# A change to a kernel

A Trainium2 kernel in raw Bass. Each change is traced through the code before it is run; then its result is given, and at the end why.

## The inputs

From the reference program:

~~~python
D_MODEL = 2048
BATCH = 1
SEQ = 512
DEPTH = 1
DEC_BATCH = 8
DEC_SEQ = 8
PAST_LEN = 4096
PAGE_SIZE = 128
POOL_WIDTH = D_MODEL // 2
POOL_WINDOWS = (2, 4, 8, 16)
POOL_GROUPS = len(POOL_WINDOWS)
POOL_GROUP_DIM = POOL_WIDTH // POOL_GROUPS
POOL_BUF = max(POOL_WINDOWS) - 1
LRU_WIDTH = D_MODEL
LRU_BLOCKS = 16
LRU_BLOCK_DIM = LRU_WIDTH // LRU_BLOCKS
CONV_WIDTH = 4
CONV_BUF = CONV_WIDTH - 1
LRU_C = 8.0
IN_COLS = 2 * POOL_WIDTH + 2 * LRU_WIDTH + 2 * D_MODEL
DEEPNORM_ALPHA = (2.0 * DEPTH) ** 0.25
DEEPNORM_BETA = (8.0 * DEPTH) ** -0.25
LN_EPS = 1e-5
kernel_name = "hybrid_pool_rglru_gated_merge_step"
_drawn_inputs = setup_inputs
def setup_inputs(seed: int = 0) -> dict:
    key = jax.random.key(seed)
    ks = jax.random.split(key, 24)
    nrm = lambda k, shape, s: jax.random.normal(k, shape, jnp.float32) * s
    a_base = jax.random.uniform(ks[14], (DEPTH, LRU_WIDTH), jnp.float32, 0.9, 0.999)
    sig = a_base ** (1.0 / LRU_C)
    lru_L = jnp.log(sig) - jnp.log1p(-sig)
    return {
        "x_prompt": nrm(ks[0], (BATCH, SEQ, D_MODEL), 1.0),
        "x_sample": nrm(ks[1], (DEC_BATCH, DEC_SEQ, D_MODEL), 1.0),
        "state_pool": nrm(ks[2], (DEPTH, DEC_BATCH, POOL_BUF, POOL_WIDTH), 1.0),
        "state_conv": nrm(ks[3], (DEPTH, DEC_BATCH, CONV_BUF, LRU_WIDTH), 1.0),
        "state_h": nrm(ks[4], (DEPTH, DEC_BATCH, LRU_WIDTH), 0.5),
        "w_in": nrm(ks[5], (DEPTH, D_MODEL, IN_COLS), D_MODEL ** -0.5),
        "b_merge": nrm(ks[6], (DEPTH, 2, D_MODEL), 0.02),
        "pool_w": nrm(ks[7], (DEPTH, POOL_GROUPS, POOL_GROUP_DIM, POOL_GROUP_DIM), POOL_GROUP_DIM ** -0.5),
        "pool_scale": 1.0 + nrm(ks[8], (DEPTH, POOL_WIDTH), 0.1),
        "conv_w": nrm(ks[9], (DEPTH, CONV_WIDTH, LRU_WIDTH), CONV_WIDTH ** -0.5),
        "conv_b": nrm(ks[10], (DEPTH, LRU_WIDTH), 0.02),
        "lru_wa": nrm(ks[11], (DEPTH, LRU_BLOCKS, LRU_BLOCK_DIM, LRU_BLOCK_DIM), LRU_BLOCK_DIM ** -0.5),
        "lru_ba": nrm(ks[12], (DEPTH, LRU_WIDTH), 0.02),
        "lru_wx": nrm(ks[13], (DEPTH, LRU_BLOCKS, LRU_BLOCK_DIM, LRU_BLOCK_DIM), LRU_BLOCK_DIM ** -0.5),
        "lru_bx": nrm(ks[15], (DEPTH, LRU_WIDTH), 0.02),
        "lru_L": lru_L,
        "w_proj_a": nrm(ks[16], (DEPTH, POOL_WIDTH, D_MODEL), DEEPNORM_BETA * POOL_WIDTH ** -0.5),
        "w_proj_b": nrm(ks[17], (DEPTH, LRU_WIDTH, D_MODEL), DEEPNORM_BETA * LRU_WIDTH ** -0.5),
        "w_out": nrm(ks[18], (DEPTH, D_MODEL, D_MODEL), DEEPNORM_BETA * D_MODEL ** -0.5),
        "ln_g": 1.0 + nrm(ks[19], (DEPTH, D_MODEL), 0.02),
        "ln_b": nrm(ks[20], (DEPTH, D_MODEL), 0.02),
    }
def setup_inputs(seed=0):
    import zlib
    import numpy as np
    out = dict(_drawn_inputs(seed))
    spreads = {}
    factors = {'b_merge': 8.0,
     'pool_scale': 7.027,
     'lru_ba': 8.0,
     'lru_bx': 7.555,
     'ln_g': 2.906,
     'ln_b': 2.87}
    for name, (base, spread) in spreads.items():
        noise = np.random.default_rng([zlib.crc32(name.encode()), seed]).standard_normal(out[name].shape)
        drawn = base * np.exp(spread * noise) if base else spread * noise
        out[name] = __import__('jax').numpy.asarray(drawn.astype(out[name].dtype))
    for name, factor in factors.items():
        out[name] = (out[name] * factor).astype(out[name].dtype)
    return out
~~~

## The kernel

This version passes the check below. Parts that the changes do not touch are left out, as marked.

~~~python
from contextlib import ExitStack
import concourse.bass as bass
from concourse import mybir
P = 128
F32 = mybir.dt.float32
F32R = mybir.dt.float32r
ALU = mybir.AluOpType
ACT = mybir.ActivationFunctionType
ds = bass.ds
INPUTS = ["x_prompt", "x_sample", "state_pool", "state_conv", "state_h", "w_in", "b_merge", "pool_w",
          "pool_scale", "conv_w", "conv_b", "lru_wa", "lru_ba", "lru_wx", "lru_bx", "lru_L",
          "w_proj_a", "w_proj_b", "w_out", "ln_g", "ln_b"]
def build(nc, a, host, out):
    SEQ, D = a["x_prompt"].shape[1:]
    NSEQ, NEW = a["x_sample"].shape[:2]
    HIST, PW = a["state_pool"].shape[2:]
    CH = a["state_conv"].shape[2]
    TAPS = CH + 1
    GROUPS = a["pool_w"].shape[1]
    GD = PW // GROUPS
    SAMP = NSEQ * NEW
    T = SEQ + SAMP
    TH = T // 2
    DT, PT_ = D // P, PW // P
    BLOCKS = a["lru_wa"].shape[1]
    CK = 4
    RING = 4
    WIDTHS = (2, 4, 8, 16)
    ALPHA = 2.0 ** 0.25
    EPS = 1e-5
    XT = SEQ // P
    PSEG, CSEG = HIST + NEW, CH + NEW
    PEXT = HIST + SEQ + NSEQ * PSEG
    CEXT = CH + SEQ + NSEQ * CSEG
    XE = CEXT - CH
    XEH = XE // 2
    SROWS = 1 + NSEQ
    PROWS, CROWS = HIST + SAMP, CH * SROWS
    COL_UA, COL_GA, COL_UB = 0, PW, 2 * PW
    COL_GB, COL_MA = COL_UB + D, COL_UB + 2 * D
    COL_MB = COL_MA + D
    PER_GATE, PER_POOL, PER_PROJA, PER_LRU, PER_PROJB, PER_OUT = 8, 16, 12, 8, 8, 8
    Q_GATE = 0
    Q_POOL = Q_GATE + DT // 2 * PER_GATE
    Q_PROJA = Q_POOL + GROUPS * PER_POOL
    Q_LRU = Q_PROJA + DT // 2 * PER_PROJA
    Q_PROJB = Q_LRU + BLOCKS * PER_LRU
    Q_OUT = Q_PROJB + DT // 2 * PER_PROJB
    Q_END = Q_OUT + DT // 2 * PER_OUT
    x_prompt = a["x_prompt"][0].rearrange("(t p) d -> t p d", p=P)
    x_sample = a["x_sample"].rearrange("b s d -> (b s) d")
    y_prompt = out[0][0].rearrange("(t p) d -> t p d", p=P)
    y_sample = out[1].rearrange("b s d -> (b s) d")
    w_in, w_pa, w_pb, w_out = a["w_in"][0], a["w_proj_a"][0], a["w_proj_b"][0], a["w_out"][0]
    gate_b_dram = nc.dram_tensor("gate_b_scratch", (DT, P, T), F32, kind="Internal").ap()
    part_a_dram = nc.dram_tensor("part_a_scratch", (DT, P, T), F32, kind="Internal").ap()
    DVE_TILES, POOL_TILES = (0, 1, 2, 4), (3,)
    ROW_STORES = NSEQ + 7
    STORES = 1 + XT + 1
    XBLOCKS = DT // CK
    X_BANKS = XBLOCKS * (XT + 1)
    SETUP_BANKS = X_BANKS + 5
    with ExitStack() as ctx:
        def sem(name):
            return ctx.enter_context(nc.semaphore(name))
        def alloc(stack, name, shape, dt=F32):
            return stack.enter_context(nc.sbuf_tensor(name, shape, dt))
        xh = alloc(ctx, "xh", [P, DT, T], F32R)
        xl = alloc(ctx, "xl", [P, DT, T], F32R)
        weight_raw = alloc(ctx, "weight_raw", [P, RING, CK, P])
        weight_hi = alloc(ctx, "weight_hi", [P, RING, CK, P], F32R)
        weight_lo = alloc(ctx, "weight_lo", [P, RING, CK, P], F32R)
        ident = alloc(ctx, "ident", [P, P])
# ... lines 74 to 85 left out
        CONV_W, CONV_B, LRU_BA, LRU_BX, LRU_L = 0, TAPS * DT, (TAPS + 1) * DT, (TAPS + 2) * DT, (TAPS + 3) * DT
# ... lines 87 to 108 left out
        with ExitStack() as s:
            z = alloc(s, "z", [P, XT + 1, D])
            gamma = alloc(s, "gamma", [P, D])
            beta = alloc(s, "beta", [P, D])
            out_sb = [alloc(s, f"out_sb{i}", [P, T]) for i in range(2)]
            stats = alloc(s, "stats", [P, XT + 1, DT, 6])
            moments = alloc(s, "moments", [P, XT + 1, 2])
            rstd = [alloc(s, f"rstd{i}", [P, XT + 1]) for i in range(4)]
        big = ctx.enter_context(nc.sbuf_tensor("big_region", [P, 2 * DT * T], F32))
        with ExitStack() as s:
            conv_x_hi = alloc(s, "conv_x_hi", [P, CEXT], F32R)
            conv_x_lo = alloc(s, "conv_x_lo", [P, CEXT], F32R)
# ... lines 121 to 143 left out
            alloc(s, "below_merged", [P, 876])
            merged = alloc(s, "merged", [P, T])
            rows_sb = alloc(s, "rows_sb", [P, 3, 4 * P])
        ps = ctx.enter_context(nc.psum_tensor("ps", [P, 8, 512], F32))
        def pair(i, n=TH):
            return ps[:, 2 * i:2 * i + 2, 0:n]
        def halves(ap):
            return ap.rearrange("p (h n) -> p h n", h=2)
        def f32(ap):
            return ap.bitcast(F32)
# ... lines 154 to 164 left out
        weight_hi_ready, weight_lo_ready, chunk_done = sem("weight_hi_ready"), sem("weight_lo_ready"), sem("chunk_done")
# ... lines 166 to 191 left out
        gated_ready, merge_ready, merged_hi, merged_lo = sem("gated_ready"), sem("merge_ready"), sem("merged_hi"), sem("merged_lo")
        rows_turned, rows_ready = sem("rows_turned"), sem("rows_ready")
        z_loaded, moments_ready, shift_ready = sem("z_loaded"), sem("moments_ready"), sem("shift_ready")
        pool_scaled, pool_normed = sem("pool_scaled"), sem("pool_normed")
        out_copied, out_turned, z_added, z_stats = sem("out_copied"), sem("out_turned"), sem("z_added"), sem("z_stats")
        norm_step, root_var, centred, normed = sem("norm_step"), sem("root_var"), sem("centred"), sem("normed")
        stored, rows_stored = sem("stored"), sem("rows_stored")
        block = ctx.enter_context(nc.Block())
        def wait(eng, s, value):
            if isinstance(value, int) and value <= 0:
                return
            eng.wait_ge(s, value)
        def rounds(i, per, q0):
            return i * (per // RING) + q0 // RING
# ... lines 206 to 210 left out
        TURNED_BEFORE = [9, 13, 17] + [X_BANKS] * (PER_GATE - 3)
        SPLIT_BEFORE = [5, 9, 13, 17] + [X_BANKS] * (PER_GATE - 4)
# ... lines 213 to 217 left out
                done = before[q]
                chunk(q)
        PROJB_FIRST = [(m, c) for m in range(2) for c in range(DT // CK - 1)] + [(m, DT // CK - 1) for m in range(2)]
        def store(eng, t):
            if t < XT:
                eng.dma_start(y_prompt[t], z[:, t]).then_inc(stored, 16)
            else:
                eng.dma_start(y_sample, z[0:SAMP, t]).then_inc(stored, 16)
        @block.sync
        def _(sync):
            def tile(w, m, r, j, base=0, rows=D, paired=0):
                w = w[:, base:base + min(w.shape[1] - base, D)].rearrange("k (m n) -> k m n", n=P)
                for k in range(j, j + rows // (CK * P)):
                    if paired and k % 2 and k + 1 < paired:
                        wait(sync, weight_lo_ready, r * RING + (k + 2 - RING))
                    elif not paired or k % 2 or k == 0:
                        wait(sync, weight_lo_ready, r * RING + (k + 1 - RING))
                    sync.dma_start(weight_raw[:, k % RING],
                                   w[(k - j) * CK * P:(k - j + 1) * CK * P, ds(m, 1), :].rearrange("(c p) o n -> p c (o n)", p=P))\
                        .then_inc(raw_landed[k % RING], 16)
            def load_x(c):
                cols = slice(c * CK * P, (c + 1) * CK * P)
                sync.dma_start(x_rows[:, 0:XT, cols], a["x_prompt"][0][:, cols].rearrange("(t p) d -> p t d", p=P)).then_inc(x_landed[c], 16)
                sync.dma_start(x_rows[0:SAMP, XT, cols], x_sample[:, cols]).then_inc(x_landed[c], 16)
            def load_chunk(q):
                c, m = divmod(q, 2)
                wait(sync, weight_lo_ready, q + 1 - RING)
                sync.dma_start(weight_raw[:, q % RING],
                               w_in[c * CK * P:(c + 1) * CK * P, COL_MB + m * P:COL_MB + (m + 1) * P].rearrange("(c p) n -> p c n", p=P))\
                    .then_inc(raw_landed[q % RING], 16)
            def gate(i):
                for m in range(2):
                    tile(w_in, i * 2 + m, rounds(i, PER_GATE, Q_GATE), 4 * m, COL_MB)
            load_x(0)
            for q in range(PER_GATE):
                load_chunk(q)
                if q in (0, 1, 3):
                    load_x(q // 2 + 1 + q % 2)
            sync.dma_start(conv_state[:, :], a["state_conv"][0].rearrange("b s d -> (b s) d")).then_inc(states_landed, 16)
            sync.dma_start(h_state[:, :], a["state_h"][0]).then_inc(states_landed, 16)
            sync.dma_start(pool_state[:, :], a["state_pool"][0].rearrange("b s d -> (b s) d")).then_inc(states_landed, 16)
            sync.dma_start(out[5][0][:, 0:HIST - NEW, :], a["state_pool"][0][:, NEW:, :]).then_inc(stored, 16)
            with sync.Fori(1, DT // 2) as i:
                gate(i)
            with sync.Fori(0, GROUPS) as g:
                for n, part in enumerate((COL_UA, COL_UA + P, COL_GA, COL_GA + P)):
                    tile(w_in, g * (GD // P), rounds(g, PER_POOL, Q_POOL), 4 * n, part)
            with sync.Fori(0, DT // 2) as i:
                for m in range(2):
                    tile(w_in, i * 2 + m, rounds(i, PER_PROJA, Q_PROJA), 4 * m, COL_MA, paired=PER_PROJA)
                for m in range(2):
                    tile(w_pa, i * 2 + m, rounds(i, PER_PROJA, Q_PROJA), 8 + 2 * m, rows=PW, paired=PER_PROJA)
            with sync.Fori(0, BLOCKS) as n:
                tile(w_in, n, rounds(n, PER_LRU, Q_LRU), 0, COL_UB)
                tile(w_in, n, rounds(n, PER_LRU, Q_LRU), 4, COL_GB)
            for j, (m, c) in enumerate(PROJB_FIRST):
                wait(sync, weight_lo_ready, Q_PROJB + j + 1 - RING)
                sync.dma_start(weight_raw[:, j % RING],
                               w_pb[c * CK * P:(c + 1) * CK * P, m * P:(m + 1) * P].rearrange("(c p) n -> p c n", p=P))\
                    .then_inc(raw_landed[j % RING], 16)
            for w, q0, first in ((w_pb, Q_PROJB, 1), (w_out, Q_OUT, 0)):
                with sync.Fori(first, DT // 2) as i:
                    for m in range(2):
                        tile(w, i * 2 + m, rounds(i, 8, q0), 4 * m)
            for n, t in enumerate(DVE_TILES):
                sync.wait_ge(normed, n + 1)
                store(sync, t)
            sync.wait_ge(stored, 16 * STORES)
            sync.wait_ge(rows_stored, 16 * ROW_STORES)
        @block.gpsimd
        def _(pool):
# ... lines 289 to 359 left out
            def merge_inputs(i):
                for m in range(2):
                    wait(pool, merge_ready, i * 2 + (m - 1))
                    pool.wait_ge(params_ready, 1)
                    pool.dma_start(gate_in[m][:, :], gate_b_dram[ds(i * 2 + m, 1)].rearrange("o p n -> (o p) n"))\
                        .then_inc(gate_loaded[m], 16)
                    pool.dma_start(part_in[m][:, :], part_a_dram[ds(i * 2 + m, 1)].rearrange("o p n -> (o p) n"))\
                        .then_inc(gate_loaded[m], 16)
# ... lines 368 to 373 left out
            for b in range(NSEQ):
                src = rows(0, b // per)[b % per * NEW * PT_:(b % per + 1) * NEW * PT_, :]
                pool.dma_start(pool_new[b].rearrange("s j p -> (s j) p"), src).then_inc(rows_stored, 16)
            pool.dma_start(out[2][0].rearrange("b s (j p) -> (b s j) p", p=P), rows(1, 0)[0:HIST * PT_, :]).then_inc(rows_stored, 16)
            pool.dma_start(out[4][0].rearrange("b (j p) -> (b j) p", p=P), rows(1, 1)[0:DT, :]).then_inc(rows_stored, 16)
            pool.dma_start(out[7][0].rearrange("b (j p) -> (b j) p", p=P), rows(1, 2)[0:NSEQ * DT, :]).then_inc(rows_stored, 16)
            pool.dma_start(out[3][0].rearrange("b s (j p) -> (b s j) p", p=P), rows(2, 3)[0:CH * DT, :]).then_inc(rows_stored, 16)
            conv_new = out[6][0].rearrange("b s (j p) -> (b s j) p", p=P)
            for c in range(3):
                pool.dma_start(conv_new[c * P:(c + 1) * P, :], rows(2, c)).then_inc(rows_stored, 16)
            with pool.Fori(2, DT // 2) as i:
                merge_inputs(i)
            pool.wait_ge(chunk_done, Q_OUT)
            for t in range(XT):
                pool.dma_start(z[:, t], x_prompt[t]).then_inc(z_loaded, 16)
            pool.dma_start(z[0:SAMP, XT], x_sample).then_inc(z_loaded, 16)
            pool.dma_start(gamma[:, :], a["ln_g"].partition_broadcast(P)).then_inc(z_loaded, 16)
            pool.dma_start(beta[:, :], a["ln_b"].partition_broadcast(P)).then_inc(z_loaded, 16)
            for n, t in enumerate(POOL_TILES):
                pool.wait_ge(centred, n + 1)
                pool.tensor_tensor(z[:, t], z[:, t], gamma[:, :], ALU.mult).then_inc(pool_scaled, 1)
                pool.wait_ge(pool_scaled, n + 1)
                pool.tensor_tensor(z[:, t], z[:, t], beta[:, :], ALU.add).then_inc(pool_normed, 1)
        @block.scalar
        def _(act):
            def split(r, j):
                act.wait_ge(raw_landed[j % RING], r * 16 + 16 * (j // RING + 1))
                wait(act, chunk_done, r * RING + (j + 1 - RING))
                act.activation(weight_hi[:, j % RING], weight_raw[:, j % RING], ACT.Copy).then_inc(weight_hi_ready, 1)
            def steps(r, per, tail, own, last=False):
                for j in range(per):
                    if not (last and j + 3 >= per):
                        split(r, j + 3)
                    tail(j)
                    own(j)
            act.dma_start(ident[:, :], host["identity"]).then_inc(ident_landed, 16)
            act.dma_start(counts[:, :], host["reciprocals"]).then_inc(consts_landed, 16)
            for row, name in ((CONV_W, "conv_w"), (CONV_B, "conv_b"), (LRU_BA, "lru_ba"), (LRU_BX, "lru_bx"), (LRU_L, "lru_L")):
                v = a[name].rearrange("o (n p) -> (o n) p", p=P) if len(a[name].shape) == 2 else \
                    a[name].rearrange("o k (n p) -> (o k n) p", p=P)
                act.dma_start(chan_rows[row:row + v.shape[0], :], v).then_inc(consts_landed, 16)
            act.dma_start(bias_rows[0:2 * DT, :], a["b_merge"].rearrange("o k (n p) -> (o k n) p", p=P)).then_inc(consts_landed, 16)
            act.dma_start(bias_rows[2 * DT:, :], a["pool_scale"].rearrange("o (n p) -> (o n) p", p=P)).then_inc(consts_landed, 16)
            def round_x(s):
                c, t, n = x_step(s)
                act.wait_ge(setup_turned, s + 1)
                act.activation(xh[:, CK * c:CK * c + CK, t * P:t * P + n],
                               setup_bank(s)[:, 0:CK * n].rearrange("p (k n) -> p k n", n=n), ACT.Copy).then_inc(setup_hi, 1)
            setup_order(round_x, lambda q: split(0, q), SPLIT_BEFORE)
            act.wait_ge(param_step, 1)
# ... lines 424 to 495 left out
                def own(j):
                    if j in (4, 8):
                        m = j // 4 - 1
                        act.wait_ge(chunk_done, r * RING + j)
                        wait(act, part_ready, i * 2 + (m - 1))
                        act.wait_ge(params_ready, 1)
                        act.activation(halves(ma_tanh[m][:, :]), pair(m), ACT.Tanh, bias=gate_col(0, i * 2 + m), scale=0.5)\
                            .then_inc(ma_tanh_ready, 1)
# ... lines 504 to 563 left out
            def merge_round(m):
                act.wait_ge(merge_ready, m + 1)
                act.wait_ge(params_ready, 1)
                act.activation(xh[:, ds(m, 1), :].rearrange("p o n -> p (o n)"), merged[:, :], ACT.Copy, scale=0.5).then_inc(merged_hi, 1)
            def merge_tail(i):
                return lambda j: merge_round(i * 2 + 1) if j == 1 else None
# ... lines 570 to 573 left out
            for b in range(3):
                act.activation(rows_sb[:, b], ps[:, 4 + b], ACT.Copy).then_inc(rows_ready, 1)
            with act.Fori(1, DT // 2) as i:
                proj_b(i, merge_tail(i - 1))
            def out_copy(i, m, r, j):
                act.wait_ge(chunk_done, r * RING + j)
                wait(act, out_turned, i * 2 + (m - 1))
                act.activation(halves(out_sb[m][:, :]), pair(m), ACT.Copy).then_inc(out_copied, 1)
            def out_tail(i, r):
                return lambda j: out_copy(i, 1, r, 0) if j == 0 else None
            def project(i, tail, last=False):
                r = rounds(i, PER_OUT, Q_OUT)
                steps(r, PER_OUT, tail, lambda j: out_copy(i, 0, r, 4) if j == 4 else None, last)
            project(0, merge_tail(DT // 2 - 1))
            with act.Fori(1, DT // 2 - 1) as i:
                project(i, out_tail(i - 1, rounds(i, PER_OUT, Q_OUT)))
            project(DT // 2 - 1, out_tail(DT // 2 - 2, rounds(DT // 2 - 1, PER_OUT, Q_OUT)), last=True)
            out_copy(DT // 2 - 1, 1, Q_END // RING, 0)
            act.wait_ge(norm_step, 2)
            act.activation(rstd[1][:, :], rstd[0][:, :], ACT.Sqrt).then_inc(root_var, 1)
            act.wait_ge(shift_ready, 1)
            for t in POOL_TILES:
                act.activation(z[:, t], z[:, t], ACT.Identity, bias=rstd[3][:, t:t + 1], scale=rstd[2][:, t:t + 1])\
                    .then_inc(centred, 1)
            for n, t in enumerate(POOL_TILES):
                act.wait_ge(pool_normed, n + 1)
                store(act, t)
        @block.vector
        def _(dve):
            def split(r, j):
                dve.wait_ge(weight_hi_ready, r * RING + (j + 1))
                dve.tensor_tensor(weight_lo[:, j % RING], weight_raw[:, j % RING], f32(weight_hi[:, j % RING]),
                                  ALU.subtract).then_inc(weight_lo_ready, 1)
            def steps(r, per, tail, own, last=False):
                for j in range(per):
                    if not (last and j + 3 >= per):
                        split(r, j + 3)
                    tail(j)
                    own(j)
            def rest_x(s):
# ... lines 614 to 616 left out
                dve.tensor_tensor(xl[:, CK * c:CK * c + CK, cols], setup_bank(s)[:, 0:CK * n].rearrange("p (k n) -> p k n", n=n),
                                  f32(xh[:, CK * c:CK * c + CK, cols]), ALU.subtract).then_inc(setup_taken, 1)
            setup_order(rest_x, lambda q: split(0, q), SPLIT_BEFORE)
            dve.wait_ge(setup_turned, X_BANKS + 1)
            src = setup_bank(X_BANKS)
            dve.tensor_copy(chan[:, :], src[:, 0:P])
            dve.tensor_scalar(bias_m[:, :], src[:, P:P + 2 * DT + PT_], 0.5, None, ALU.mult).then_inc(setup_taken, 1)
            count = 0
            def param(ins):
                nonlocal count
                count += 1
# ... lines 628 to 738 left out
            def lru_tail(n):
                X = slice(0, XE)
# ... lines 741 to 784 left out
                def own(j):
                    if j == 4:
                        dve.wait_ge(conv_ext_ready, n + 1)
                        dve.wait_ge(pads_zero, 3)
                        dve.tensor_scalar(conv_x[:, 0:XE], conv_ext[:, 0:XE], chan[:, ds(n + CONV_W, 1)], chan[:, ds(n + CONV_B, 1)],
                                          ALU.mult, ALU.add).then_inc(tap_done[0], 1)
                        for k in range(1, TAPS):
                            dve.wait_ge(tap_done[k - 1], n + 1)
                            dve.scalar_tensor_tensor(out=conv_x[:, 0:XE], in0=conv_ext[:, k:k + XE], scalar=chan[:, ds(n + (CONV_W + k * DT), 1)],
                                                     in1=conv_x[:, 0:XE], op0=ALU.mult, op1=ALU.add).then_inc(tap_done[k], 1)
                    if j == 6:
                        dve.wait_ge(conv_hi, n + 1)
                        dve.tensor_tensor(conv_x_lo[:, 0:XE], conv_x[:, 0:XE], f32(conv_x_hi[:, 0:XE]), ALU.subtract).then_inc(conv_lo, 1)
                        dve.wait_ge(small_hi_ready, n + 1)
                        dve.tensor_tensor(small_lo[:], small_raw[:], f32(small_hi[:]), ALU.subtract).then_inc(small_lo_ready, 1)
# ... lines 800 to 816 left out
            def merge_tail(i, r):
                def tail(j):
                    if j == 0:
                        merge(i, 1, r, 0)
                    if j == 1:
                        merge_rest(i * 2 + 1)
                return tail
            def proj_b(i, tail, merge_at=(4, 5)):
                r = rounds(i, PER_PROJB, Q_PROJB)
                def own(j):
                    if j == merge_at[0]:
                        merge(i, 0, r, j)
                    if j == merge_at[1]:
                        merge_rest(i * 2)
# ... lines 831 to 834 left out
            def residual(i, m):
                tile_ = i * 2 + m
                dve.wait_ge(z_loaded, 16 * (XT + 3))
                dve.wait_ge(out_turned, tile_ + 1)
                zp = z[:, 0:XT, ds(tile_ * P, P)]
                dve.scalar_tensor_tensor(out=zp, in0=zp, scalar=ALPHA, in1=ps[:, 4 + 2 * m].rearrange("p (t n) -> p t n", n=P),
                                         op0=ALU.mult, op1=ALU.add)
                zs = z[0:SAMP, XT, ds(tile_ * P, P)]
                dve.scalar_tensor_tensor(out=zs, in0=zs, scalar=ALPHA, in1=ps[0:SAMP, 5 + 2 * m, 0:P],
                                         op0=ALU.mult, op1=ALU.add).then_inc(z_added, 1)
            def statistics(i, m):
                tile_ = i * 2 + m
                dve.wait_ge(z_added, tile_ + 1)
                for t in range(XT + 1):
                    n = P if t < XT else SAMP
                    ins = dve.bn_stats(stats[0:n, t, ds(tile_, 1), :].rearrange("p o s -> p (o s)"), z[0:n, t, ds(tile_ * P, P)])
                ins.then_inc(z_stats, 1)
            def out_tail(i):
                def tail(j):
                    if j == 2:
                        residual(i, 1)
                    if j == 3:
                        statistics(i, 1)
                return tail
            def project(i, tail, last=False):
                def own(j):
                    if j == 6:
                        residual(i, 0)
                    if j == 7:
                        statistics(i, 0)
                steps(rounds(i, PER_OUT, Q_OUT), PER_OUT, tail, own, last)
            project(0, merge_tail(DT // 2 - 1, Q_OUT // RING))
            with dve.Fori(1, DT // 2 - 1) as i:
                project(i, out_tail(i - 1))
            project(DT // 2 - 1, out_tail(DT // 2 - 2), last=True)
            residual(DT // 2 - 1, 1)
            statistics(DT // 2 - 1, 1)
            dve.wait_ge(z_stats, DT)
            dve.memset(moments[:], 1.0).then_inc(norm_step, 1)
            dve.wait_ge(norm_step, 1)
            for t in range(XT + 1):
                n = P if t < XT else SAMP
                ins = dve.bn_aggr(moments[0:n, t, :], stats[0:n, t].rearrange("p m s -> p (m s)"))
            ins.then_inc(moments_ready, 1)
            dve.wait_ge(moments_ready, 1)
            mean, var = moments[:, :, 0], moments[:, :, 1]
            v, y, y2, t3 = (x[:, :] for x in (rstd[0], rstd[2], rstd[1], rstd[3]))
            dve.tensor_scalar(v, var, EPS, None, ALU.add).then_inc(norm_step, 1)
            dve.wait_ge(root_var, 1)
            norm = 2
            def link(ins):
                nonlocal norm
                norm += 1
                ins.then_inc(norm_step, 1)
                dve.wait_ge(norm_step, norm)
            link(dve.reciprocal(y, y2))
            link(dve.tensor_tensor(t3, y, y, ALU.mult))
            link(dve.tensor_tensor(t3, t3, v, ALU.mult))
            link(dve.tensor_scalar(t3, t3, -0.5, 1.5, ALU.mult, ALU.add))
            link(dve.tensor_tensor(y, y, t3, ALU.mult))
            dve.scalar_tensor_tensor(out=t3, in0=mean, scalar=-1.0, in1=y, op0=ALU.mult, op1=ALU.mult).then_inc(shift_ready, 1)
            for k, t in enumerate(DVE_TILES):
                n = P if t < XT else SAMP
                zt = z[0:n, t]
                link(dve.scalar_tensor_tensor(out=zt, in0=zt, scalar=moments[0:n, t, 0:1], in1=gamma[0:n, :],
                                              op0=ALU.subtract, op1=ALU.mult))
                dve.scalar_tensor_tensor(out=zt, in0=zt, scalar=rstd[2][0:n, t:t + 1], in1=beta[0:n, :],
                                         op0=ALU.mult, op1=ALU.add).then_inc(normed, 1)
        @block.tensor
        def _(pe):
            def products(out_halves, hi, lo, xs_h, xs_l, first, last):
                n = 0
                terms = ((hi, xs_h), (hi, xs_l), (lo, xs_h))
                for w, xs in terms:
                    for h in range(2):
                        ins = pe.matmul(out_halves[h], w, xs[h], start=first and n == 0, stop=last and n == 2)
                    n += 1
                return ins
            def chunk(r, j, p, rhs_h, rhs_l, k0, ks):
                pe.wait_ge(weight_lo_ready, r * RING + (j + 1))
                for c in range(CK):
                    k = k0 + c
                    ins = products([ps[:, 2 * p + h, 0:TH] for h in range(2)], weight_hi[:, j % RING, c, :], weight_lo[:, j % RING, c, :],
                                   [rhs_h[:, k, h * TH:(h + 1) * TH] for h in range(2)],
                                   [rhs_l[:, k, h * TH:(h + 1) * TH] for h in range(2)], k == 0, k == ks - 1)
                ins.then_inc(chunk_done, 1)
            def x_tile(r, j, p):
                for c in range(DT // CK):
# ... lines 923 to 1033 left out
            for b, src, first, c in tiles:
                ins = pe.transpose(ps[:, 4 + b, c * P:(c + 1) * P], src[:, first:first + P], ident[:, :])
            ins.then_inc(rows_turned, 1)
            with pe.Fori(1, DT // 2) as i:
                proj_b(i)
            def turn(i, m):
                pe.wait_ge(out_copied, i * 2 + (m + 1))
                pe.wait_ge(rows_ready, 3)
                wait(pe, z_added, i * 2 + (m - 1))
                for t in range(XT):
                    pe.transpose(ps[:, 4 + 2 * m, t * P:(t + 1) * P], out_sb[m][:, t * P:(t + 1) * P], ident[:, :])
                pe.transpose(ps[0:SAMP, 5 + 2 * m, 0:P], out_sb[m][:, SEQ:T], ident[:, :]).then_inc(out_turned, 1)
            def project(i, before):
                r = rounds(i, PER_OUT, Q_OUT)
                for m in range(2):
                    pe.wait_ge(merge_ready, DT - 1 + m)
                    wait(pe, out_copied, i * 2 + (m - 1))
                    for c in range(DT // CK):
                        pe.wait_ge(merged_lo, (c + 1) * CK)
                        chunk(r, 4 * m + c, m, xh, xl, c * CK, DT)
                        if c == 0 and (m or before is not None):
                            turn(*((i, 0) if m else (before, 1)))
            project(0, None)
            with pe.Fori(1, DT // 2) as i:
                project(i, i - 1)
            turn(DT // 2 - 1, 1)
def kernel(**inputs):
    import numpy as np
    import concourse.bacc as bacc
# ... lines 1063 to 1068 left out
    aps = {n: nc.dram_tensor(n, v.shape, mybir.dt.from_np(v.dtype), kind="ExternalInput").ap() for n, v in arrays.items()}
# ... lines 1070 to 1074 left out
    outs = [nc.dram_tensor(f"out_{i}", s, F32, kind="ExternalOutput").ap() for i, s in enumerate(shapes)]
# ... lines 1076 to 1079 left out
~~~

## The check

Each version is built for the chip and then run in the instruction-level simulator with its race detector on. The run must end, and the outputs must be finite and agree with the reference within bounds. A version can fail by a data race, a semaphore race, a deadlock, NaN or inf, wrong values, a read of memory that it has not written, or a refusal by the build. The simulator fills memory that was never written with NaN and refuses most reads of bytes that still belong to an earlier tile. The race detector takes semaphore waits and drains, with what follows from them, as order. Queue order serves between TensorE's matmuls and transposes, except in the row-tile case below; on another engine it does not order a compute instruction's write after an earlier compute instruction's read, whatever the distance. It also counts as data races, when nothing orders them, two engines on one PSUM bank and 32-partition quadrant, reads included; two matmuls from different row tiles of one tiling mode into one bank and quadrant; and two Pool instructions in which different Q7 cores both read or both write the same 16 partitions, the cores being counted from each operand's start partition. A wait on an engine's compute instruction covers its earlier compute instructions. Most reads of SBUF or PSUM bytes last written under another tensor's name are refused, padding included.

## Change 1, to the kernel above

~~~diff
--- before.py
+++ after.py
@@ -54,9 +54,12 @@
     w_in, w_pa, w_pb, w_out = a["w_in"][0], a["w_proj_a"][0], a["w_proj_b"][0], a["w_out"][0]
     gate_b_dram = nc.dram_tensor("gate_b_scratch", (DT, P, T), F32, kind="Internal").ap()
     part_a_dram = nc.dram_tensor("part_a_scratch", (DT, P, T), F32, kind="Internal").ap()
-    DVE_TILES, POOL_TILES = (0, 1, 2, 4), (3,)
+    EARLY, LATE = range(0, XT // 2), range(XT // 2, XT + 1)
+    TE = len(EARLY) * P
+    TL = T - TE
+    SHIFT_ROWS = 66
     ROW_STORES = NSEQ + 7
-    STORES = 1 + XT + 1
+    STORES = 1 + len(LATE) + 2 * len(EARLY)
     XBLOCKS = DT // CK
     X_BANKS = XBLOCKS * (XT + 1)
     SETUP_BANKS = X_BANKS + 5
@@ -111,9 +114,11 @@
             gamma = alloc(s, "gamma", [P, D])
             beta = alloc(s, "beta", [P, D])
             out_sb = [alloc(s, f"out_sb{i}", [P, T]) for i in range(2)]
+            minus_one = alloc(s, "minus_one", [P, 4])
             stats = alloc(s, "stats", [P, XT + 1, DT, 6])
             moments = alloc(s, "moments", [P, XT + 1, 2])
             rstd = [alloc(s, f"rstd{i}", [P, XT + 1]) for i in range(4)]
+            scale_raw = alloc(s, "scale_raw", [P, D])
         big = ctx.enter_context(nc.sbuf_tensor("big_region", [P, 2 * DT * T], F32))
         with ExitStack() as s:
             conv_x_hi = alloc(s, "conv_x_hi", [P, CEXT], F32R)
@@ -144,6 +149,13 @@
             alloc(s, "below_merged", [P, 876])
             merged = alloc(s, "merged", [P, T])
             rows_sb = alloc(s, "rows_sb", [P, 3, 4 * P])
+        with ExitStack() as s:
+            more_lo = alloc(s, "more_lo", [P, RING, CK, P], F32R)
+            shift_cols = alloc(s, "shift_cols", [P, len(EARLY), SHIFT_ROWS])
+            shift_rows = alloc(s, "shift_rows", [P, len(EARLY), P], F32R)
+            alloc(s, "below_more_hi", [P, (4 * T + 876 + T) - RING * CK * P - len(EARLY) * (SHIFT_ROWS + P)])
+            more_hi = alloc(s, "more_hi", [P, RING, CK, P], F32R)
+            scale_rows = alloc(s, "scale_rows", [P, D], F32R)
         ps = ctx.enter_context(nc.psum_tensor("ps", [P, 8, 512], F32))
         def pair(i, n=TH):
             return ps[:, 2 * i:2 * i + 2, 0:n]
@@ -192,6 +204,9 @@
         gated_ready, merge_ready, merged_hi, merged_lo = sem("gated_ready"), sem("merge_ready"), sem("merged_hi"), sem("merged_lo")
         rows_turned, rows_ready = sem("rows_turned"), sem("rows_ready")
         z_loaded, moments_ready, shift_ready = sem("z_loaded"), sem("moments_ready"), sem("shift_ready")
+        early_done, z_scaled, var_ready, y_ready = sem("early_done"), sem("z_scaled"), sem("var_ready"), sem("y_ready")
+        rows_zero, scale_loaded, scale_hi, scale_lo = sem("rows_zero"), sem("scale_loaded"), sem("scale_hi"), sem("scale_lo")
+        shift_turned, shift_hi, shift_lo, shift_spread = sem("shift_turned"), sem("shift_hi"), sem("shift_lo"), sem("shift_spread")
         pool_scaled, pool_normed = sem("pool_scaled"), sem("pool_normed")
         out_copied, out_turned, z_added, z_stats = sem("out_copied"), sem("out_turned"), sem("z_added"), sem("z_stats")
         norm_step, root_var, centred, normed = sem("norm_step"), sem("root_var"), sem("centred"), sem("normed")
@@ -218,11 +233,6 @@
                 done = before[q]
                 chunk(q)
         PROJB_FIRST = [(m, c) for m in range(2) for c in range(DT // CK - 1)] + [(m, DT // CK - 1) for m in range(2)]
-        def store(eng, t):
-            if t < XT:
-                eng.dma_start(y_prompt[t], z[:, t]).then_inc(stored, 16)
-            else:
-                eng.dma_start(y_sample, z[0:SAMP, t]).then_inc(stored, 16)
         @block.sync
         def _(sync):
             def tile(w, m, r, j, base=0, rows=D, paired=0):
@@ -279,9 +289,13 @@
                 with sync.Fori(first, DT // 2) as i:
                     for m in range(2):
                         tile(w, i * 2 + m, rounds(i, 8, q0), 4 * m)
-            for n, t in enumerate(DVE_TILES):
+            for n, t in enumerate(LATE[:-1]):
                 sync.wait_ge(normed, n + 1)
-                store(sync, t)
+                sync.dma_start(y_prompt[t], z[:, t]).then_inc(stored, 16)
+            for n in range(2 * len(EARLY)):
+                t, cols = n // 2, slice(n % 2 * D // 2, (n % 2 + 1) * D // 2)
+                sync.wait_ge(y_ready, n + 1)
+                sync.dma_start(y_prompt[t][:, cols], z[:, t, cols]).then_inc(stored, 16)
             sync.wait_ge(stored, 16 * STORES)
             sync.wait_ge(rows_stored, 16 * ROW_STORES)
         @block.gpsimd
@@ -384,22 +398,28 @@
             with pool.Fori(2, DT // 2) as i:
                 merge_inputs(i)
             pool.wait_ge(chunk_done, Q_OUT)
+            pool.memset(scale_raw[0:SHIFT_ROWS, :], 0.0).then_inc(rows_zero, 1)
             for t in range(XT):
                 pool.dma_start(z[:, t], x_prompt[t]).then_inc(z_loaded, 16)
             pool.dma_start(z[0:SAMP, XT], x_sample).then_inc(z_loaded, 16)
             pool.dma_start(gamma[:, :], a["ln_g"].partition_broadcast(P)).then_inc(z_loaded, 16)
             pool.dma_start(beta[:, :], a["ln_b"].partition_broadcast(P)).then_inc(z_loaded, 16)
-            for n, t in enumerate(POOL_TILES):
-                pool.wait_ge(centred, n + 1)
-                pool.tensor_tensor(z[:, t], z[:, t], gamma[:, :], ALU.mult).then_inc(pool_scaled, 1)
-                pool.wait_ge(pool_scaled, n + 1)
-                pool.tensor_tensor(z[:, t], z[:, t], beta[:, :], ALU.add).then_inc(pool_normed, 1)
+            pool.wait_ge(rows_zero, 1)
+            for row in range(0, SHIFT_ROWS, 32):
+                pool.dma_start(scale_raw[row:row + 1, :], a["ln_g"]).then_inc(scale_loaded, 16)
+                pool.dma_start(scale_raw[row + 1:row + 2, :], a["ln_b"]).then_inc(scale_loaded, 16)
+            pool.wait_ge(centred, 1)
+            zs = z[0:SAMP, XT]
+            pool.tensor_tensor(zs, zs, gamma[0:SAMP, :], ALU.mult).then_inc(pool_scaled, 1)
+            pool.wait_ge(pool_scaled, 1)
+            pool.tensor_tensor(zs, zs, beta[0:SAMP, :], ALU.add).then_inc(pool_normed, 1)
         @block.scalar
         def _(act):
-            def split(r, j):
+            def split(r, j, hi=weight_hi):
                 act.wait_ge(raw_landed[j % RING], r * 16 + 16 * (j // RING + 1))
-                wait(act, chunk_done, r * RING + (j + 1 - RING))
-                act.activation(weight_hi[:, j % RING], weight_raw[:, j % RING], ACT.Copy).then_inc(weight_hi_ready, 1)
+                if hi is weight_hi:
+                    wait(act, chunk_done, r * RING + (j + 1 - RING))
+                act.activation(hi[:, j % RING], weight_raw[:, j % RING], ACT.Copy).then_inc(weight_hi_ready, 1)
             def steps(r, per, tail, own, last=False):
                 for j in range(per):
                     if not (last and j + 3 >= per):
@@ -581,28 +601,48 @@
                 act.activation(halves(out_sb[m][:, :]), pair(m), ACT.Copy).then_inc(out_copied, 1)
             def out_tail(i, r):
                 return lambda j: out_copy(i, 1, r, 0) if j == 0 else None
-            def project(i, tail, last=False):
+            def project(i, tail):
                 r = rounds(i, PER_OUT, Q_OUT)
-                steps(r, PER_OUT, tail, lambda j: out_copy(i, 0, r, 4) if j == 4 else None, last)
+                steps(r, PER_OUT, tail, lambda j: out_copy(i, 0, r, 4) if j == 4 else None)
             project(0, merge_tail(DT // 2 - 1))
+            act.wait_ge(scale_loaded, 16 * 6)
+            act.activation(scale_rows[0:SHIFT_ROWS, :], scale_raw[0:SHIFT_ROWS, :], ACT.Copy).then_inc(scale_hi, 1)
             with act.Fori(1, DT // 2 - 1) as i:
                 project(i, out_tail(i - 1, rounds(i, PER_OUT, Q_OUT)))
-            project(DT // 2 - 1, out_tail(DT // 2 - 2, rounds(DT // 2 - 1, PER_OUT, Q_OUT)), last=True)
-            out_copy(DT // 2 - 1, 1, Q_END // RING, 0)
-            act.wait_ge(norm_step, 2)
-            act.activation(rstd[1][:, :], rstd[0][:, :], ACT.Sqrt).then_inc(root_var, 1)
+            r = Q_END // RING - 2
+            split(r, RING - 1)
+            out_copy(DT // 2 - 2, 1, r, 0)
+            act.wait_ge(rows_stored, 16 * ROW_STORES)
+            for j in range(RING, PER_OUT):
+                split(r, j, more_hi)
+            for m in range(2):
+                act.wait_ge(chunk_done, r * RING + 4 * (m + 1))
+                act.wait_ge(out_turned, DT - 3 + m)
+                act.activation(out_sb[m][:, TE:T], ps[:, 2 * m, 0:TL], ACT.Copy).then_inc(out_copied, 1)
+            def deviation(n):
+                act.wait_ge(var_ready, n)
+                tiles = LATE if n == 1 else EARLY
+                sl = slice(tiles[0], tiles[-1] + 1)
+                act.activation(rstd[1][:, sl], rstd[0][:, sl], ACT.Sqrt).then_inc(root_var, 1)
+            def early_copy(m):
+                act.wait_ge(early_done, m + 1)
+                act.activation(out_sb[m][:, 0:TE], ps[:, 2 * m + 1, 0:TE], ACT.Copy).then_inc(out_copied, 1)
+            deviation(1)
+            early_copy(0)
             act.wait_ge(shift_ready, 1)
-            for t in POOL_TILES:
-                act.activation(z[:, t], z[:, t], ACT.Identity, bias=rstd[3][:, t:t + 1], scale=rstd[2][:, t:t + 1])\
-                    .then_inc(centred, 1)
-            for n, t in enumerate(POOL_TILES):
-                act.wait_ge(pool_normed, n + 1)
-                store(act, t)
+            act.activation(z[0:SAMP, XT], z[0:SAMP, XT], ACT.Identity, bias=rstd[3][0:SAMP, XT:XT + 1],
+                           scale=rstd[2][0:SAMP, XT:XT + 1]).then_inc(centred, 1)
+            early_copy(1)
+            deviation(2)
+            act.wait_ge(shift_turned, 1)
+            act.activation(shift_rows[0:SHIFT_ROWS, :, :].rearrange("p t n -> p (t n)"), ps[0:SHIFT_ROWS, 0, 0:TE], ACT.Copy).then_inc(shift_hi, 1)
+            act.wait_ge(pool_normed, 1)
+            act.dma_start(y_sample, z[0:SAMP, XT]).then_inc(stored, 16)
         @block.vector
         def _(dve):
-            def split(r, j):
+            def split(r, j, hi=weight_hi, lo=weight_lo):
                 dve.wait_ge(weight_hi_ready, r * RING + (j + 1))
-                dve.tensor_tensor(weight_lo[:, j % RING], weight_raw[:, j % RING], f32(weight_hi[:, j % RING]),
+                dve.tensor_tensor(lo[:, j % RING], weight_raw[:, j % RING], f32(hi[:, j % RING]),
                                   ALU.subtract).then_inc(weight_lo_ready, 1)
             def steps(r, per, tail, own, last=False):
                 for j in range(per):
@@ -856,50 +896,111 @@
                     if j == 3:
                         statistics(i, 1)
                 return tail
-            def project(i, tail, last=False):
+            def project(i, tail):
                 def own(j):
                     if j == 6:
                         residual(i, 0)
                     if j == 7:
                         statistics(i, 0)
-                steps(rounds(i, PER_OUT, Q_OUT), PER_OUT, tail, own, last)
+                steps(rounds(i, PER_OUT, Q_OUT), PER_OUT, tail, own)
             project(0, merge_tail(DT // 2 - 1, Q_OUT // RING))
+            dve.wait_ge(scale_hi, 1)
+            low = slice(32, 34)
+            dve.tensor_tensor(scale_rows[low, :], scale_raw[low, :], f32(scale_rows[low, :]), ALU.subtract).then_inc(scale_lo, 1)
+            dve.memset(minus_one[:], -1.0)
+            dve.memset(shift_cols[:], 0.0).then_inc(rows_zero, 1)
+            dve.wait_ge(rows_zero, 2)
+            dve.memset(shift_cols[:, :, 1:34:32], 1.0).then_inc(rows_zero, 1)
+            dve.memset(moments[:], 1.0).then_inc(rows_zero, 1)
             with dve.Fori(1, DT // 2 - 1) as i:
                 project(i, out_tail(i - 1))
-            project(DT // 2 - 1, out_tail(DT // 2 - 2), last=True)
-            residual(DT // 2 - 1, 1)
-            statistics(DT // 2 - 1, 1)
-            dve.wait_ge(z_stats, DT)
-            dve.memset(moments[:], 1.0).then_inc(norm_step, 1)
-            dve.wait_ge(norm_step, 1)
-            for t in range(XT + 1):
-                n = P if t < XT else SAMP
-                ins = dve.bn_aggr(moments[0:n, t, :], stats[0:n, t].rearrange("p m s -> p (m s)"))
-            ins.then_inc(moments_ready, 1)
-            dve.wait_ge(moments_ready, 1)
-            mean, var = moments[:, :, 0], moments[:, :, 1]
-            v, y, y2, t3 = (x[:, :] for x in (rstd[0], rstd[2], rstd[1], rstd[3]))
-            dve.tensor_scalar(v, var, EPS, None, ALU.add).then_inc(norm_step, 1)
-            dve.wait_ge(root_var, 1)
-            norm = 2
+            def scaled(tiles, cols):
+                for t in tiles:
+                    ins = dve.tensor_tensor(z[:, t, cols], z[:, t, cols], gamma[:, cols], ALU.mult)
+                ins.then_inc(z_scaled, 1)
+            def part_residual(n, m, tiles):
+                cols = slice((DT - 2 + m) * P, (DT - 1 + m) * P)
+                dve.wait_ge(out_turned, n)
+                full = [t for t in tiles if t < XT]
+                zp = z[:, full[0]:full[-1] + 1, cols]
+                ins = dve.scalar_tensor_tensor(out=zp, in0=zp, scalar=ALPHA,
+                                               in1=ps[:, 4 + 2 * m, full[0] * P:(full[-1] + 1) * P].rearrange("p (t n) -> p t n", n=P),
+                                               op0=ALU.mult, op1=ALU.add)
+                if XT in tiles:
+                    zs = z[0:SAMP, XT, cols]
+                    ins = dve.scalar_tensor_tensor(out=zs, in0=zs, scalar=ALPHA, in1=ps[0:SAMP, 5 + 2 * m, 0:P],
+                                                   op0=ALU.mult, op1=ALU.add)
+                ins.then_inc(z_added, 1)
+                dve.wait_ge(z_added, n)
+                for t in tiles:
+                    rows = P if t < XT else SAMP
+                    ins = dve.bn_stats(stats[0:rows, t, DT - 2 + m, :], z[0:rows, t, cols])
+                ins.then_inc(z_stats, 1)
+            def deviations(n, tiles):
+                of = slice(tiles[0], tiles[-1] + 1)
+                dve.wait_ge(z_stats, DT + 2 * (n - 1))
+                dve.wait_ge(rows_zero, 4)
+                for t in tiles:
+                    rows = P if t < XT else SAMP
+                    ins = dve.bn_aggr(moments[0:rows, t, :], stats[0:rows, t].rearrange("p m s -> p (m s)"))
+                ins.then_inc(moments_ready, 1)
+                dve.wait_ge(moments_ready, n)
+                v, y, y2, t3 = (x[:, of] for x in (rstd[0], rstd[2], rstd[1], rstd[3]))
+                dve.tensor_scalar(v, moments[:, of, 1], EPS, None, ALU.add).then_inc(var_ready, 1)
+                dve.wait_ge(root_var, n)
+                link(dve.reciprocal(y, y2))
+                link(dve.tensor_tensor(t3, y, y, ALU.mult))
+                link(dve.tensor_tensor(t3, t3, v, ALU.mult))
+                link(dve.tensor_scalar(t3, t3, -0.5, 1.5, ALU.mult, ALU.add))
+                link(dve.tensor_tensor(y, y, t3, ALU.mult))
+            norm = 0
             def link(ins):
                 nonlocal norm
                 norm += 1
                 ins.then_inc(norm_step, 1)
                 dve.wait_ge(norm_step, norm)
-            link(dve.reciprocal(y, y2))
-            link(dve.tensor_tensor(t3, y, y, ALU.mult))
-            link(dve.tensor_tensor(t3, t3, v, ALU.mult))
-            link(dve.tensor_scalar(t3, t3, -0.5, 1.5, ALU.mult, ALU.add))
-            link(dve.tensor_tensor(y, y, t3, ALU.mult))
-            dve.scalar_tensor_tensor(out=t3, in0=mean, scalar=-1.0, in1=y, op0=ALU.mult, op1=ALU.mult).then_inc(shift_ready, 1)
-            for k, t in enumerate(DVE_TILES):
-                n = P if t < XT else SAMP
-                zt = z[0:n, t]
-                link(dve.scalar_tensor_tensor(out=zt, in0=zt, scalar=moments[0:n, t, 0:1], in1=gamma[0:n, :],
+            r = Q_END // RING - 2
+            split(r, RING - 1)
+            split(r, RING, more_hi, more_lo)
+            residual(DT // 2 - 2, 1)
+            split(r, RING + 1, more_hi, more_lo)
+            statistics(DT // 2 - 2, 1)
+            split(r, RING + 2, more_hi, more_lo)
+            split(r, RING + 3, more_hi, more_lo)
+            dve.wait_ge(z_stats, DT - 2)
+            scaled(EARLY, slice(0, (DT - 2) * P))
+            for m in range(2):
+                part_residual(DT - 1 + m, m, LATE)
+            deviations(1, LATE)
+            dve.scalar_tensor_tensor(out=rstd[3][:, XT:XT + 1], in0=moments[:, XT:XT + 1, 0], scalar=-1.0, in1=rstd[2][:, XT:XT + 1],
+                                     op0=ALU.mult, op1=ALU.mult).then_inc(shift_ready, 1)
+            def normalise(t):
+                zt = z[:, t]
+                link(dve.scalar_tensor_tensor(out=zt, in0=zt, scalar=moments[:, t, 0:1], in1=gamma[:, :],
                                               op0=ALU.subtract, op1=ALU.mult))
-                dve.scalar_tensor_tensor(out=zt, in0=zt, scalar=rstd[2][0:n, t:t + 1], in1=beta[0:n, :],
+                dve.scalar_tensor_tensor(out=zt, in0=zt, scalar=rstd[2][:, t:t + 1], in1=beta[:, :],
                                          op0=ALU.mult, op1=ALU.add).then_inc(normed, 1)
+            normalise(LATE[0])
+            part_residual(DT + 1, 0, EARLY)
+            normalise(LATE[1])
+            part_residual(DT + 2, 1, EARLY)
+            deviations(2, EARLY)
+            for t in EARLY:
+                ins = dve.tensor_scalar(shift_cols[:, t, 0:65:32], minus_one[:, 0:3], moments[:, t, 0:1], rstd[2][:, t:t + 1],
+                                        ALU.mult, ALU.mult)
+            ins.then_inc(shift_spread, 1)
+            dve.wait_ge(z_stats, DT + 2)
+            scaled(EARLY, slice((DT - 2) * P, D))
+            dve.wait_ge(shift_hi, 1)
+            dve.tensor_tensor(shift_rows[64:66, :, :].rearrange("p t n -> p (t n)"), ps[64:66, 0, 0:TE],
+                              f32(shift_rows[64:66, :, :].rearrange("p t n -> p (t n)")), ALU.subtract).then_inc(shift_lo, 1)
+            dve.wait_ge(z_scaled, 2)
+            for n in range(2 * len(EARLY)):
+                t, cols = n // 2, slice(n % 2 * D // 2, (n % 2 + 1) * D // 2)
+                dve.wait_ge(shift_spread, 2 + n)
+                dve.scalar_tensor_tensor(out=z[:, t, cols].rearrange("p (b n) -> p b n", b=2), in0=z[:, t, cols].rearrange("p (b n) -> p b n", b=2),
+                                         scalar=rstd[2][:, t:t + 1], in1=ps[:, 2 * n:2 * n + 2, :], op0=ALU.mult, op1=ALU.add)\
+                    .then_inc(y_ready, 1)
         @block.tensor
         def _(pe):
             def products(out_halves, hi, lo, xs_h, xs_l, first, last):
@@ -1054,9 +1155,60 @@
                         if c == 0 and (m or before is not None):
                             turn(*((i, 0) if m else (before, 1)))
             project(0, None)
-            with pe.Fori(1, DT // 2) as i:
+            with pe.Fori(1, DT // 2 - 1) as i:
                 project(i, i - 1)
-            turn(DT // 2 - 1, 1)
+            def part_turn(n, m, tiles):
+                pe.wait_ge(out_copied, n)
+                pe.wait_ge(z_added, n - 2)
+                for t in tiles:
+                    if t < XT:
+                        ins = pe.transpose(ps[:, 4 + 2 * m, t * P:(t + 1) * P], out_sb[m][:, t * P:(t + 1) * P], ident[:, :])
+                    else:
+                        ins = pe.transpose(ps[0:SAMP, 5 + 2 * m, 0:P], out_sb[m][:, SEQ:T], ident[:, :])
+                ins.then_inc(out_turned, 1)
+            def part_chunk(j, bank, tokens):
+                hi, lo = (weight_hi, weight_lo) if j < RING else (more_hi, more_lo)
+                c = j % RING
+                for kk in range(CK):
+                    k = c * CK + kk
+                    for n, (w, x) in enumerate(((hi, xh), (hi, xl), (lo, xh))):
+                        ins = pe.matmul(ps[:, bank, 0:tokens.stop - tokens.start], w[:, c, kk, :], x[:, k, tokens],
+                                        start=k == 0 and n == 0, stop=k == DT - 1 and n == 2)
+                return ins
+            r = Q_END // RING - 2
+            for j in range(PER_OUT):
+                m = j // RING
+                if j % RING == 0:
+                    pe.wait_ge(out_copied, DT - 3 + m)
+                pe.wait_ge(weight_lo_ready, r * RING + (j + 1))
+                part_chunk(j, 2 * m, slice(TE, T)).then_inc(chunk_done, 1)
+                if j == 0:
+                    turn(DT // 2 - 2, 1)
+                if j == RING:
+                    part_turn(DT - 1, 0, LATE)
+            for j in range(PER_OUT):
+                m = j // RING
+                ins = part_chunk(j, 2 * m + 1, slice(0, TE))
+                if j % RING == RING - 1:
+                    ins.then_inc(early_done, 1)
+                if j == 0:
+                    part_turn(DT, 1, LATE)
+                if j == RING:
+                    part_turn(DT + 1, 0, EARLY)
+            part_turn(DT + 2, 1, EARLY)
+            pe.wait_ge(shift_spread, 1)
+            for t in EARLY:
+                ins = pe.transpose(ps[0:SHIFT_ROWS, 0, t * P:(t + 1) * P], shift_cols[:, t, :], ident[:, :])
+            ins.then_inc(shift_turned, 1)
+            pe.wait_ge(shift_lo, 1)
+            pe.wait_ge(scale_lo, 1)
+            pe.wait_ge(z_added, DT + 2)
+            for t in EARLY:
+                for b in range(D // 512):
+                    ins = pe.matmul(ps[:, t * (D // 512) + b, :], shift_rows[0:SHIFT_ROWS, t, :], scale_rows[0:SHIFT_ROWS, b * 512:(b + 1) * 512],
+                                    start=True, stop=True)
+                    if b % 2:
+                        ins.then_inc(shift_spread, 1)
 def kernel(**inputs):
     import numpy as np
     import concourse.bacc as bacc
~~~

### Trace

1. Hunks, in order.
 - Constants: EARLY = 0..1, LATE = 2..4, TE = 256, TL = 320, SHIFT_ROWS = 66; STORES = 1+3+4 = 8.
 - Region over `big`: adds `minus_one`, `scale_raw`.
 - New overlay: `more_lo`, `shift_cols`, `shift_rows`, `below_more_hi`, `more_hi`, `scale_rows`.
 - Twelve new semaphores; `store` removed.
 - Sync: stores keyed on `normed` (t = 2, 3) and `y_ready` (four half tiles).
 - Pool: zeroes `scale_raw`, six row loads, normalises the sample tile.
 - Scalar: `hi=` argument; `scale_rows` copy; last projection round written out; late/early copies, two square roots, `shift_rows`.
 - Vector: `lo=` argument; constant setup; split residuals, `deviations`, final multiply-add from PSUM.
 - Tensor: loop stops at i = 6; late tokens in banks 0, 2, early in 1, 3; shift transposes in bank 0; rank-66 product into banks 0..7.

2. Does the enlarged z region stay inside `big`? Bytes per partition: z 40960, gamma and beta 16384, out_sb 4608, minus_one 16, stats 1920, moments 40, rstd 80, scale_raw 8192: 72200. `big` is 2·16·576·4 = 73728. The 1528 spare bytes absorb padding. `scale_raw` takes over bytes of `big` that the old layout left alone; its first write follows `pool.wait_ge(chunk_done, Q_OUT)`, the gate z already uses, after PE's projection reads.

3. Where does the overlay land? In floats, padding aside: more_lo 0..2048, shift_cols to 2180, shift_rows to 2436, pad 1320 to 3756, more_hi to 5804, scale_rows to 7852. Four T-wide tensors, 876, and `merged` reach 3756 on the same count, so more_hi meets `rows_sb` (1536 floats, to 5292). The tensors below `below_merged` are among left-out lines; the pad formula counts 4T. Total space cannot be formed from the printed lines.
 The row stores still read rows_sb when? `act.wait_ge(rows_stored, 16 * ROW_STORES)` stands before the first more_hi write. scale_rows lies above rows_sb and is written after `scale_loaded`, hence after chunk Q_OUT.

4. shift_cols and more_lo fall on the merge inputs. Can the Vector memset overtake the last merge read? In project(0), `residual(0, 0)` waits `out_turned` 1; PE's turn(0,0) comes after m=1, c=0, which waits `merge_ready` 16. So tile 15's merge is finished before the memset. The body of merge is left out. The more_lo writes come later still.

5. `rows_zero`: could Vector's increments meet Pool's wait for 1? Vector's first increment follows `scale_hi`, which follows `scale_loaded` 96 (rows 0, 32, 64, two DMAs each: 6·16), which follows Pool's wait. Hence Pool's memset is always the first. Vector's wait for 2 is then its shift_cols memset; 3 and 4 are the ones and moments. minus_one precedes the increment waited for. No ambiguous count.

6. Weights in the last round, r = Q_END//4 − 2. The i = 6 steps split j = 0..2 of this round; then `split(r, RING - 1)` does 3, and 4..7 go to more_hi/more_lo. weight_hi and weight_lo slots 0..3 are never rewritten, so PE's second pass over them is valid. Raw slots: sync's last wait, k = 7, is r·4+4, given by Vector's split 3. Vector's residual(6,1) sits between splits 4 and 5; it needs out_turned 14, from PE after late chunk j = 0, which needs only weight 1. No cycle.

7. Copies and turns. out_copied stands at 14 after tile 13. PE waits 13 before bank 0 and 14 before bank 2, the last readers of pairs 0 and 1. Late copies make 15 and 16, after out_turned 13 and 14, so out_sb is free; early copies make 17 and 18 and touch columns 0:256, disjoint from the late 256:576. part_turn(n) waits out_copied n and z_added n−2: 15→13, 16→14, 17→15, 18→16, each the previous reader of banks 4–5 or 6–7. Scalar reads bank 0 while PE fills bank 2: different banks.

8. Deadlock through the tail? Scalar: deviation(1), early_copy(0), shift_ready, early_copy(1), deviation(2). deviation(1) needs z_stats 16, hence out_turned 16; PE gives that after early j = 0, without any early copy. early_copy(0) needs early_done 1 at j = 3; part_turn(17) follows j = 4. Vector's part_residual(17) follows normalise(2). early_copy(1) needs shift_ready, already issued, and j = 7. Then 18, deviations(2), root_var 2. Nothing waits backwards.

9. Statistics. z_stats: 14 ordinary, 16 after late, 18 after early. First `scaled` touches columns 0:1792 after 14; the last 256 columns are scaled only after 18, so bn_stats sees unscaled z. bn_aggr follows rows_zero 4; rows 64..127 of tile 4 hold 1.0. rstd columns 2:5 and 0:2 are disjoint between the two passes, and each in-place link waits norm_step, which only Vector raises now.

10. Shift algebra. Transposed rows: 0, 32, 64 = −mean·rstd; 1, 33 = 1; 65 = 0. scale_rows: rows 0/1 and 64/65 high parts, 32/33 low parts after the subtraction. `shift_rows[64:66]` becomes the low part. The product is hi·hi + hi·lo + lo·hi of shift·gamma, plus beta hi and lo. All 66 rows of both operands are written under their own names: `scale_raw` by memset then DMA, `scale_rows` by Scalar, `shift_rows` from PSUM rows 0..65. With z·gamma already formed, z·gamma·rstd plus this is the layer norm.
 Slices: 0:65:32 gives 3 columns, matching minus_one[:, 0:3]; 1:34:32 gives 2. Two pointer scalars are both fp32, so they share a dtype, as the Trainium skill's Vector scalar-operand page requires.

11. PSUM at the end. Shift transposes enter bank 0 after out_copied 18. Scalar reads it, then Vector on shift_hi; PE waits shift_lo, so bank 0 is idle. Banks 4–7 wait z_added 18; banks 1–3 are covered by out_copied 18. `shift_spread` is 1 from Vector, then PE's odd-b matmuls give 2..5; PE's come after its own wait on 1. Vector's n-th read takes banks 2n, 2n+1 after 2+n, both complete, since the Trainium skill's TensorE page has matmuls finish in program order. Bank t·4+b matches half n = 2t + b//2. Each `start=True` owns a whole bank, so no group is cut.

12. Legality: Vector starts at partitions 32 and 64 with both inputs in one quadrant, or one input in PSUM; one PSUM tensor per instruction; N of 320, 256 and 512 fits a bank. Pool touches only SBUF, with operands starting at partition 0 and the second operation behind `pool_scaled`. The sample tile: centred, Pool twice, pool_normed, Scalar's store. Stores: 1+2+4+1 = 8.

13. No printed line yields a fault. The riskiest new access is the rank-66 product over banks 0..7; `pe.wait_ge(shift_lo, 1)` and `pe.wait_ge(z_added, DT + 2)` close it. Residual doubt lies in left-out allocations under scale_rows and the unseen space total. The forecast is a pass.

Verdict before the run: it passes the check (chance of passing: 81 in 100).

### Result

The version passed the check.

## Why change 1 passed

A near version deadlocked:

~~~text
DeadlockException: Deadlock detected!
simulate(): machine quiescent with 18 timeline(s) still parked — deadlock:
  core 0 I-1925: parked on SemWait { wait: SyncWait { sync_type: semaphore, id: 202, ant_name: Some("out_turned"), wait_mode: sem_ge_imm, wait_value: Some(15), wait_reg: None }, receive_overhead_ns: 8 }
  core 0 I-3090: parked on SemWait { wait: SyncWait { sync_type: semaphore, id: 202, ant_name: Some("out_turned"), wait_mode: sem_ge_imm, wait_value: Some(15), wait_reg: None }, receive_overhead_ns: 7 }
[cut]
~~~

From that version to this one:

~~~diff
--- before.py
+++ after.py
@@ -618,5 +618,5 @@
             for m in range(2):
                 act.wait_ge(chunk_done, r * RING + 4 * (m + 1))
-                act.wait_ge(out_turned, DT - 1 + m)
+                act.wait_ge(out_turned, DT - 3 + m)
                 act.activation(out_sb[m][:, TE:T], ps[:, 2 * m, 0:TL], ACT.Copy).then_inc(out_copied, 1)
             def deviation(n):
@@ -938,5 +938,5 @@
                 ins.then_inc(z_stats, 1)
             def deviations(n, tiles):
-                nonlocal_ = slice(tiles[0], tiles[-1] + 1)
+                of = slice(tiles[0], tiles[-1] + 1)
                 dve.wait_ge(z_stats, DT + 2 * (n - 1))
                 dve.wait_ge(rows_zero, 4)
@@ -946,6 +946,6 @@
                 ins.then_inc(moments_ready, 1)
                 dve.wait_ge(moments_ready, n)
-                v, y, y2, t3 = (x[:, nonlocal_] for x in (rstd[0], rstd[2], rstd[1], rstd[3]))
-                dve.tensor_scalar(v, moments[:, nonlocal_, 1], EPS, None, ALU.add).then_inc(var_ready, 1)
+                v, y, y2, t3 = (x[:, of] for x in (rstd[0], rstd[2], rstd[1], rstd[3]))
+                dve.tensor_scalar(v, moments[:, of, 1], EPS, None, ALU.add).then_inc(var_ready, 1)
                 dve.wait_ge(root_var, n)
                 link(dve.reciprocal(y, y2))
~~~

The near version broke at the hand-over of `out_sb` between Scalar and PE in the last round. `part_turn(DT - 1, 0, LATE)` starts with `pe.wait_ge(out_copied, n)`, n = 15, and ends by raising `out_turned` to 15. The copy that raises `out_copied` to 15 may therefore not wait for that turn; the earlier reader of `out_sb[0]` is the turn of tile 12 (`out_turned` 13). For `out_sb[1]` it is tile 13 (14). `act.wait_ge(out_turned, DT - 3 + m)` with DT = 16 gives exactly 13 and 14.

The near version waited for `DT - 1 + m`, that is 15 and 16. Scalar then waited for a turn that waits for Scalar's own copy. The message shows two instructions parked on `out_turned` at 15. Likely one is Scalar's wait and the other `part_residual(DT - 1, 0, LATE)` on Vector; the message does not name engines. The other lines rename `nonlocal_` to `of` and change no value.

The deciding rule comes from the code: a wait must not need an increment that lies behind its own. At the tail, `pe.wait_ge(shift_lo, 1)`, `pe.wait_ge(z_added, DT + 2)` and the early `out_copied` 18 free all eight banks before the rank-66 product.

The trace in hindsight. The forecast was right. Step 7 decided it: it sets the late copies after `out_turned` 13 and 14 and pairs 15→13, 16→14, 17→15, 18→16, and step 8 walks the tail without a cycle. Step 4 rests partly on left-out lines, since the merge inputs' allocations and the body of merge are not printed, and step 3 on the pad formula with an unseen space total. The pass settles for the simulator that the build finds space and that no overlay read or race was caught. It settles nothing about the chip.

To carry over. When a loop's last round is written out by hand with copies and turns split in two, recompute each buffer-reuse wait as the count of the previous reader, and check that this count is raised before the instruction that itself waits for the copy.
